# A change to a kernel

A Trainium2 kernel in raw Bass. Each change is traced through the code before it is run; then its result is given, and at the end why.

## The inputs

From the reference program:

~~~python
D_MODEL = 1024
BATCH = 1
SEQ = 1024
DEPTH = 2
N_META = 16
CONV_CH = 512
CONV_K = 31
ATT_HEADS = 8
HEAD_DIM = 64
ATT_WIDTH = ATT_HEADS * HEAD_DIM
IDX_HEADS = 8
IDX_DIM = 64
TOPK_MAX = 256
Q_BLOCK = 128
ROPE_THETA = 10000.0
AB_SPLIT_WIDTHS = (CONV_CH, CONV_CH, ATT_WIDTH, ATT_WIDTH, ATT_WIDTH, IDX_HEADS * IDX_DIM, IDX_DIM, IDX_HEADS)
RNN_WIDTH = 1280
RNN_BLOCKS = 10
RNN_BLOCK_W = RNN_WIDTH // RNN_BLOCKS
RNN_CONV_K = 4
RG_C = 8.0
N_GROUPS = 4
EXPERTS_PER_GROUP = 8
N_EXPERTS = N_GROUPS * EXPERTS_PER_GROUP
TOP_K_INNER = 2
D_EXPERT = 512
EXPERT_BLOCK = 128
LN_EPS = 1e-5
DN_ALPHA = (2 * DEPTH) ** 0.25
DN_BETA = (8 * DEPTH) ** -0.25
N_EVEN = (DEPTH + 1) // 2
N_ODD = DEPTH // 2
kernel_name = 'hybrid_conv_dsa_rglru_hmoe'
~~~

The reference program's inputs, by name, type and shape:

~~~text
x: float32 [1, 1024, 1024]
meta_tokens: float32 [16, 1024]
ab_w_in: float32 [1, 1024, 3144]
ab_conv_w: float32 [1, 31, 512]
ab_conv_b: float32 [1, 512]
ab_ln_g: float32 [1, 512]
ab_ln_b: float32 [1, 512]
ab_w_out: float32 [1, 1024, 1024]
c_w_in: float32 [1, 1024, 2560]
c_conv_w: float32 [1, 4, 1280]
c_conv_b: float32 [1, 1280]
c_gate_a_w: float32 [1, 10, 128, 128]
c_gate_a_b: float32 [1, 1280]
c_gate_x_w: float32 [1, 10, 128, 128]
c_gate_x_b: float32 [1, 1280]
c_lambda: float32 [1, 1280]
c_w_out: float32 [1, 1280, 1024]
moe_router_group_w: float32 [2, 1024, 4]
moe_router_group_b: float32 [2, 4]
moe_router_expert_w: float32 [2, 1024, 32]
moe_router_expert_b: float32 [2, 32]
moe_w_gate: float32 [2, 32, 1024, 512]
moe_w_up: float32 [2, 32, 1024, 512]
moe_w_down: float32 [2, 32, 512, 1024]
ln_mix_g: float32 [2, 1024]
ln_mix_b: float32 [2, 1024]
ln_ffn_g: float32 [2, 1024]
ln_ffn_b: float32 [2, 1024]
~~~

## The kernel

This version passes the check below. Parts that the changes do not touch are left out, as marked.

~~~python
from contextlib import ExitStack
import numpy as np
import concourse.bass as bass
from concourse import mybir
ALU = mybir.AluOpType
ACT = mybir.ActivationFunctionType
F32 = mybir.dt.float32
F32R = mybir.dt.float32r
BF16 = mybir.dt.bfloat16
I32 = mybir.dt.int32
U32 = mybir.dt.uint32
X = mybir.AxisListType.X
P = 128
D = 1024
KC = D // P
META = 16
SEQ = 1024
T = META + SEQ
TP = 1044
TC = TP // 3
# ... lines 21 to 25 left out
RNN = 1280
RT = RNN // P
# ... lines 28 to 32 left out
MAXB = -(-(2 * T + NE * (P - 1)) // P)
# ... lines 34 to 36 left out
INDEX_PAIRS = 3
# ... lines 38 to 47 left out
NPH, TPH = T // PH, TP // PH
# ... lines 49 to 72 left out
    def __init__(self, eng, sem, base=0):
        self.eng, self.sem, self.base, self.n = eng, sem, base, 0
# ... lines 75 to 78 left out
class Ctx:
# ... lines 80 to 92 left out
    def ps(self, name, shape):
        return self.stack.enter_context(self.nc.psum_tensor(name, shape, F32))
    def sem(self, name):
        self.sems.append(self.nc.alloc_semaphore(name))
        return self.sems[-1]
# ... lines 98 to 101 left out
def project_pairs(nc, name, hT_hi, hT_lo, w_d, pair0, loops, act_step, step, last_step, steps, store, extra,
                  weights, beside, beside_act, prefetch, behind_act, behind_pool):
    with Ctx(nc) as c:
# ... lines 105 to 107 left out
        ps = [c.ps(name + f"_ps{s}", [P, 3, 512]) for s in range(2)]
# ... lines 109 to 112 left out
        taken = [c.sem(name + f"_taken{s}") for s in range(2)]
# ... lines 114 to 142 left out
        def _(act):
            def split_hi(p, s):
                act.wait_ge(w_loaded[s], 16 * p + 16)
                act.wait_ge(mm_done[s], p)
                act.activation(w_hi[:, s, :], raw[:, s, :], ACT.Copy).then_inc(hi_done[s], 1)
            def take(kind, p, s):
                act.wait_ge(mm_done[s], p + 1)
                act.wait_ge(used, max(p, 1))
                act_step(act, kind, stages[:, p % 2, :, :], ps[s], s, p).then_inc(taken[s], 1)
            for s in range(2):
                act.sem_inc(taken[s], 1)
                act.sem_inc(hi_done[s], 1)
            beside_act(act, 0)
            for kind, (a, b) in enumerate(loops):
                for p in range(a, b):
                    for s in range(2):
                        if p + 1 < n_pairs:
                            split_hi(p + 1, s)
                        beside_act(act, 4 * p + 2 * s + 1)
                        if p + 1 < n_pairs or s == 0:
                            take(kind, p, s)
                        beside_act(act, 4 * p + 2 * s + 2)
            behind_act(act)
        def lows_and_steps(eng):
# ... lines 167 to 170 left out
            def work(kind, p, steps0):
# ... lines 172 to 174 left out
                for s in range(2):
                    eng.wait_ge(taken[s], p + 2)
# ... lines 177 to 197 left out
        def _(dve):
            beside(dve)
            dve.wait_ge(taken[0], n_pairs + 1)
            dve.wait_ge(mm_done[1], n_pairs)
            last_step(dve, stages[:, (n_pairs - 1) % 2, 0, :], ps[1][:, :, 0:TC], n_pairs - 1).then_inc(finished, 1)
            dve.wait_ge(finished, 1)
        @block.tensor
        def _(pe):
            with pe.Fori(0, n_pairs) as p:
                for s in range(2):
                    pe.wait_ge(lo_done[s], p + 1)
                    pe.wait_ge(taken[s], p + 1)
                    for j in range(3):
                        for k in range(KC):
                            a, m = slice(k * P, (k + 1) * P), slice(j * TC, (j + 1) * TC)
                            last = mm3(pe, ps[s][:, j, 0:TC], (w_hi[:, s, a], w_lo[:, s, a]),
                                       (hT_hi[:, k, m], hT_lo[:, k, m]), k == 0, k == KC - 1)
                    last.then_inc(mm_done[s], 1)
def rotary_pairs(nc, name, hT_hi, hT_lo, w_pairs_d, pair0, loops, cs, rot_d, rot0, glu=None, **kw):
# ... lines 217 to 222 left out
    def act_step(act, kind, stage, ps, s, p):
        fn = ACT.Sigmoid if kind and s == 0 else ACT.Copy
        return act.activation(stage[:, s, :].rearrange("p (j n) -> p j n", j=3), ps[:, :, 0:TC], fn)
    def step(eng, ch, kind, stage, t, p, between=None):
# ... lines 227 to 234 left out
        between()
# ... lines 236 to 238 left out
    def last_step(eng, gates, ps, p):
        tile = glu[:, (p - loops[0][1]) * TP:(p - loops[0][1] + 1) * TP].rearrange("p (r j n) -> p r j n", r=PH, j=3)
        return eng.tensor_tensor(tile, gates.rearrange("p (j n r) -> p r j n", j=3, r=PH), ps.rearrange("p j (n r) -> p r j n", r=PH), ALU.mult)
# ... lines 242 to 258 left out
def index_and_gates(nc, hT_d, hT_hi, hT_lo, w_d, cs, cos_d, sin_d, small, const, logits, rot_d, stage, score, qi, glu, weights, relu_out):
    ORDER_P = (2, 0, 1)
    TILES = [(p, s) for p in ORDER_P for s in range(2)] + [(PAIRS - EARLY_GATES + p, s) for p in range(EARLY_GATES) for s in range(2)]
    TILES += [(INDEX_PAIRS, s) for s in range(2)]
    NI, NT = 2 * INDEX_PAIRS, len(TILES)
# ... lines 264 to 267 left out
    with Ctx(nc) as c:
# ... lines 269 to 271 left out
        bank = c.ps("ix_banks", [P, 8, 512])
# ... lines 273 to 277 left out
        h_hi_done, h_lo_done, w_hi_done, w_lo_done, tile_mm, taken, turned, stored, cs_loaded, small_loaded, zeroed, chain = (
            c.sem("qki_" + n) for n in ("h_hi", "h_lo", "w_hi", "w_lo", "mm", "taken", "turned", "stored", "cs", "small", "zeroed", "chain"))
        gate_lo_done, gate_mm, gate_taken, gated = (c.sem("gate_" + n) for n in ("w_lo", "mm", "taken", "multiplied"))
# ... lines 281 to 344 left out
        def _(act):
            def w_high(n):
                act.wait_ge(w_loaded[n % 2], 16 * (n // 2 + 1))
                if n >= 2:
                    act.wait_ge(tile_mm, min(n - 1, NI))
# ... lines 350 to 355 left out
            def take(n):
                act.wait_ge(tile_mm, n + 1)
                if n >= 2:
                    act.wait_ge(turned, n // 2)
                    act.wait_ge(wi_mm, 1)
                act.activation(stage[:, n % 2, :].rearrange("p (j n) -> p j n", j=3), tile_ps[n % 2][:, :, 0:TC], ACT.Copy
                               ).then_inc(taken, 1)
            def take_gate(g, j):
# ... lines 364 to 368 left out
                act.activation(stage[:, g % 2, j * TC:(j + 1) * TC], bank[:, j, 0:TC], (ACT.Sigmoid, ACT.Copy)[g % 2]
# ... lines 370 to 392 left out
            for n in range(NI):
                take(n)
# ... lines 395 to 408 left out
            for n in range(len(SCORE_UNITS)):
# ... lines 410 to 412 left out
                if n == 3:
                    w_high(NT - 2)
                if n and gates_behind(n - 1) // KC > gates_behind(n - 2) // KC:
                    take_gate(LEAD_TILES, gates_behind(n - 1) // KC - 1)
                    if gates_behind(n - 1) == 3 * KC:
                        w_high(NT - 1)
        @block.vector
        def _(dve):
# ... lines 421 to 428 left out
            def rotate(i):
                cos, sin = cs[:, 0, :], cs[:, 1, :]
                dve.wait_ge(taken, 2 * i + 2)
# ... lines 432 to 507 left out
        def _(pool):
# ... lines 509 to 512 left out
            for n in range(NI, NT):
                gate_low(n)
        @block.tensor
        def _(pe):
            def product(n, out, k, j):
                a, m = slice(k * P, (k + 1) * P), slice(j * TC, (j + 1) * TC)
                return mm3(pe, out, (w_hi[:, n % 2, a], w_lo[:, n % 2, a]), (hT_hi[:, k, m], hT_lo[:, k, m]), k == 0, k == KC - 1)
            def gate_steps(ms):
                for m in ms:
                    g, j, k = m // (3 * KC), m // KC % 3, m % KC
                    if m % (3 * KC) == 0:
                        pe.wait_ge(gate_lo_done, g + 1)
                    if k == 0:
                        if g:
                            pe.wait_ge(gate_taken, bank_of(g - 1, j))
                        else:
                            pe.wait_ge(taken, NI - 1)
                    last = product(NI + g, bank[:, j, 0:TC], k, j)
                    if k == KC - 1:
                        last.then_inc(gate_mm, 1)
# ... lines 533 to 544 left out
            for k in range(KC):
                pe.wait_ge(h_lo_done, k + 1)
                for n in range(2):
                    if k == 0:
                        pe.wait_ge(w_lo_done, n + 1)
                    for j in range(3):
                        last = product(n, tile_ps[n][:, j, 0:TC], k, j)
                    if k == KC - 1:
                        last.then_inc(tile_mm, 1)
            for n in range(2, NI):
                pe.wait_ge(w_lo_done, n + 1)
                pe.wait_ge(taken, n - 1)
                for j in range(3):
                    for k in range(KC):
                        last = product(n, tile_ps[n % 2][:, j, 0:TC], k, j)
                last.then_inc(tile_mm, 1)
# ... lines 561 to 567 left out
            gate_steps(range(LEAD))
# ... lines 569 to 572 left out
            pe.wait_ge(taken, NI)
            for h in range(HEADS):
                o, q, a = side_ps[:, h * TAIL:(h + 1) * TAIL], qi[:, h, tok0(NB - 1):T], slice(CUT[-1], WIDTH[-1])
# ... lines 576 to 578 left out
            for n in range(len(SCORE_UNITS)):
                unit(n)
                gate_steps(range(LEAD + gates_behind(n - 1), LEAD + gates_behind(n)))
ON_ACT = (5, 7, 8)
class Keys:
# ... lines 584 to 587 left out
    def in_psum(self, c):
        ps = c.ps("key_ps", [P, 512])
        self.most, self.keep, self.bit = ps[:, 0:8], ps[:, 8:16].bitcast(U32), ps[:, 16:24].bitcast(U32)
# ... lines 591 to 619 left out
    def fix(self, ch, score, junk):
        dve = ch.eng
        for b in ON_ACT:
            n, w = PICKED.index(b), WIDTH[b]
            s, eq, cum = score[:, AT[b]:AT[b] + w], junk[:, 0:w], junk[:, T:T + w]
# ... lines 625 to 638 left out
VB = 7
VALUES_AFTER = {3: (0, 1), 4: (2, 3), 5: (4, 5, 6), 6: (7, 8)}
OUTER = 4
def project_v(nc, const, hT_hi, hT_lo, raw, loaded, first_chunk, v, score, keys, glu, glu_d, load_first):
    W = HEADS * HD
    with Ctx(nc) as c:
        own_hi, own_lo = c.sb("wv_hi", [P, KC - 1, W], F32R), c.sb("wv_lo", [P, KC - 1, W], F32R)
        hi, lo = ([one] + [own[:, k, :] for k in range(KC - 1)] for one, own in zip(first_chunk, (own_hi, own_lo)))
        z_, eq_, cum_ = c.sb("vs_z", [P, 2, T]), c.sb("vs_eq", [P, T]), c.sb("vs_cum", [P, T])
        masked = c.sb("masked", [P, 1])
        ones = lambda w: const[:, C_ONE:C_ONE + 1].broadcast_to([P, w])
        ps = [c.ps(f"v_ps{s}", [P, 512]) for s in range(VB)]
# ... lines 651 to 655 left out
        def halves(b, odd):
            n = toks(b)
            src = ps[b % VB][0:n, :].rearrange("p (t o d) -> p t o d", o=2, d=HD)[:, :, odd, :]
# ... lines 659 to 683 left out
        def _(pe):
            def product(b, k):
                m, n = slice(tok0(b), tok0(b) + toks(b)), toks(b)
                return mm3(pe, ps[b % VB][0:n, :], (hT_hi[:, k, m], hT_lo[:, k, m]), (hi[k], lo[k]), k == 0, k == KC - 1)
# ... lines 688 to 700 left out
        def _(act):
            def take(b):
                act.wait_ge(mm_done, b + 1)
                if b == 0:
                    act.wait_ge(v_zero, 1)
                for odd in range(2):
                    src, own, _ = halves(b, odd)
                    act.activation(own, src, ACT.Copy).then_inc(v_hi_done, 1)
# ... lines 709 to 723 left out
            for n in range(NPICK):
# ... lines 725 to 727 left out
                for b in VALUES_AFTER.get(n, ()):
                    if b < VB:
                        take(b)
            mask(NPICK - 1)
            for b in range(VB, NB):
                take(b)
# ... lines 734 to 788 left out
def denominator_at(n):
    t, g = divmod(n + 1 - DEN_AFTER - PAIR_END, PAIR_END)
# ... lines 791 to 812 left out
def attention_and_conv(nc, first, band_loaded, loaded, const, v, score, oT, glu4, cb, lnp, a_d, aT):
# ... lines 814 to 816 left out
    with Ctx(nc) as d:
        b_raw, raw, read_head, read_band = first
        qs, k_hi, k_lo = (d.sb(n, [P, 2, TP], F32R) for n in ("q_hi_lo", "k_hi", "k_lo"))
        sm, pr = d.sb("sm", [P, 2, T]), d.sb("pr", [P, 2, T])
# ... lines 821 to 830 left out
        s_ps = d.ps("s_ps", [P, 3 * 512])
        t_ps = [d.ps(f"t_ps{i}", [P, 512]) for i in range(2)]
        o_ps = [d.ps(f"o_ps{i}", [P, 512]) for i in range(2)]
        c_ps = d.ps("c_ps", [P, 512])
# ... lines 835 to 855 left out
        def groups(n, early):
            part = slice(0, EARLY_GROUPS) if early else slice(EARLY_GROUPS, None)
# ... lines 858 to 883 left out
        def _(pool):
            def split(h, part):
                s, j = h % 2, part // 2
                hi, lo, rows = ((qs, qs, slice(64, P)), (k_hi, k_lo, slice(0, P)))[j]
# ... lines 888 to 927 left out
        def _(pe):
            phase = const[:, C_PHASE:C_PHASE + P]
            def taps(ms):
                for m in ms:
                    g, r = divmod(m, BANDS)
                    if g < FIRST_TAPS // BANDS:
                        k, part = divmod(r, 2) if r < 2 * SHIFTS else (r - 2 * SHIFTS, 2)
                    else:
                        k, part = divmod(r, 3)
# ... lines 937 to 944 left out
                    w, a = slice(k * P, (k + 1) * P), slice(PAD - k, PAD - k + NPH)
# ... lines 946 to 1026 left out
        def _(act):
# ... lines 1028 to 1082 left out
            def o_lows(u):
                h, (m, q, _) = STEPS[UNITS[u][0]][0], rows_of(u)
                own, other = ((slice(0, HD), slice(HD, P)), (slice(HD, P), slice(0, HD)))[h % 2]
# ... lines 1086 to 1115 left out
        def _(dve):
# ... lines 1117 to 1134 left out
            def take_out(u):
                h, (m, q, blocks) = STEPS[UNITS[u][0]][0], rows_of(u)
                own, t = slice((h % 2) * HD, (h % 2 + 1) * HD), h // 2
                if m == 1:
                    dst = oT[own, t, 0:META].rearrange("p (i q) -> p i q", i=1)
                else:
                    dst = oT[own, t, META:T].rearrange("p (i q) -> p i q", q=P)[:, blocks[0] - 1:blocks[1]:blocks[1] - blocks[0], :]
# ... lines 1142 to 1211 left out
HALVES = (slice(0, 512), slice(512, 1024))
def layer_norm_rows(dve, ch, x, add_rows, between, stat, gb, q, out, out_free, var_done, root_done, normed, n):
    for j, a in enumerate(HALVES):
        if j:
            between()
# ... lines 1217 to 1229 left out
class Picks:
# ... lines 1231 to 1242 left out
    def choose(self, dve, link, const, logits, b, first, chosen):
# ... lines 1244 to 1258 left out
        if b == first:
# ... lines 1260 to 1264 left out
    def count(self, pe, out, b, first):
        last = pe.matmul(out, self.tri[:, 0, :], self.both[:, b, :], start=True, stop=b == first)
        if b > first:
            last = pe.matmul(out, self.tri[:, 1, :], self.run[:, b - 1, :], start=False, stop=True)
        return last
    def place(self, dve, link, const, work, ranks, B, first, read, nth, made):
# ... lines 1271 to 1280 left out
        for j in range(2):
            for b in range(B.start, B.stop):
                col = 2 * (first * NB + b) + j
# ... lines 1284 to 1288 left out
def mix_out(nc, name, const, srcs, w_d, resid_d, gb_d, wr_d, rb_d, h_d, sum_d, logits, picks, first, scratch=None):
    K = sum(n for _, n, _ in srcs)
    src_tiles, k0 = [], 0
    for arr, n, phased in srcs:
        src_tiles.append((arr, n, slice(k0, k0 + n), phased))
# ... lines 1294 to 1303 left out
    with Ctx(nc) as c:
# ... lines 1305 to 1311 left out
        y_ps2 = [c.ps(name + f"_y{s}", [P, 2, 512]) for s in range(2)]
        t_ps, l_ps, rank_ps = c.ps(name + "_t", [P, 2, 512]), c.ps(name + "_l", [P, 512]), c.ps(name + "_rk", [P, 512])
# ... lines 1314 to 1323 left out
        blocks, row0 = list(range(first, NB)), tok0(first)
# ... lines 1325 to 1340 left out
        def _(pool):
            for n, b in enumerate(blocks):
                pool.wait_ge(normed, 2 * n + 2)
                for dst in (h_d, sum_d):
# ... lines 1345 to 1373 left out
        def _(dve):
# ... lines 1375 to 1396 left out
            for n, b in enumerate(blocks):
# ... lines 1398 to 1400 left out
                def between():
                    if n >= 2:
                        dve.wait_ge(rank_mm, n - 1)
                        picks.place(dve, link, const, place_work, rank_ps[:, 0:NE], slice(b - 2, b - 1), first, rank_read, n - 1, placed)
# ... lines 1405 to 1413 left out
                layer_norm_rows(dve, ch, res, add_rows, between, stat, gb, q, h2[n % 2], out_free, var_done, root_done, normed, n + 1)
# ... lines 1415 to 1419 left out
                if n:
                    add_bias(n - 1)
                    picks.choose(dve, link, const, logits, b - 1, first, chosen)
            add_bias(N - 1)
            picks.choose(dve, link, const, logits, blocks[-1], first, chosen)
        @block.tensor
        def _(pe):
# ... lines 1427 to 1460 left out
            def rank(n):
# ... lines 1462 to 1464 left out
                picks.count(pe, rank_ps[:, 0:NE], blocks[n], first).then_inc(rank_mm, 1)
# ... lines 1466 to 1482 left out
BEFORE_CHANGE, BEHIND_CHANGE = slice(0, 2), slice(2, None)
SUM_CHUNKS, GAIN_CHUNK = (2, 3, 4, 5, 0), 1
class Sums:
    def __init__(self, c, name, raw, sum_d, gb_d, first, out0):
        self.raw, self.sum_d, self.gb_d, self.out0 = raw, sum_d, gb_d, out0
        self.blocks = list(range(first, NB))
# ... lines 1489 to 1502 left out
def experts(nc, name, const, picks, h_d, sum_d, wg_d, wu_d, wd_d, first, raw, sums):
    CH, NCH = EXPERT_CHUNK, EXPERT_CHUNKS
    nb = NB - first
    B = slice(first, NB)
    n_tok = T if first == 0 else SEQ
    with Ctx(nc) as c:
# ... lines 1509 to 1531 left out
        g_ps, u_ps = c.ps(name + "g", [P, 512]), c.ps(name + "u", [P, 512])
        y_ps, xt_ps, ht_ps = c.ps(name + "yp", [P, 2, 512]), c.ps(name + "xt", [P, 2, 512]), c.ps(name + "ht", [P, 512])
# ... lines 1534 to 1592 left out
        def _(pool):
            def gather(at, rows=x):
                return pool.indirect_dma_start(rows[:], None, h_d, bass.IndirectOffsetOnAxis(at.bitcast(U32), 0),
# ... lines 1596 to 1643 left out
        def _(act):
# ... lines 1645 to 1678 left out
            def last_turn(m):
# ... lines 1680 to 1687 left out
                for j, ps in enumerate((g_ps, u_ps)):
                    ins = act.activation(x[:, 512 * j:512 * j + 512], ps[:], ACT.Copy, scale=by_slot[:, bass.ds(m + 1, 1)])
# ... lines 1690 to 1716 left out
        def _(dve):
# ... lines 1718 to 1723 left out
            def route():
                early, late = slice(first, NB - LATE), slice(NB - LATE, NB)
# ... lines 1726 to 1740 left out
                picks.place(dve, link, const, (sel, at_r, at_i), xt_ps[:, 0, 0:LATE * NE], late, first, rank_read, 1, placed)
# ... lines 1742 to 1757 left out
            def gate_values():
# ... lines 1759 to 1765 left out
                if first == 0:
# ... lines 1767 to 1840 left out
        def _(pe):
# ... lines 1842 to 1858 left out
            def up(i, g):
                ps = (g_ps, u_ps)[i // 2]
                pe.wait_ge(lo_done[i], g + 1)
                for k in range(4 * (i % 2), 4 * (i % 2) + 4):
                    a = slice((k % 4) * FE, (k % 4 + 1) * FE)
                    last = mm3(pe, ps[:], (x_hi[:, k, :], x_lo[:, k, :]), (w_hi[:, i, a], w_lo[:, i, a]),
                               k == 0, k == KC - 1)
                last.then_inc(used[i], 1)
            def first_gate():
                def cols(k):
                    return k // 4, slice((k % 4) * FE, (k % 4 + 1) * FE)
# ... lines 1870 to 1884 left out
            def down(g, beside=None):
# ... lines 1886 to 1888 left out
                for i in WD:
                    pe.wait_ge(lo_done[i], g + 1)
                    for k in (2 * i - 8, 2 * i - 7):
                        for j in range(2):
                            a = slice((k % 2) * D + j * 512, (k % 2) * D + j * 512 + 512)
# ... lines 1894 to 1898 left out
            def last_down(m):
                pe.wait_ge(h_lo_done, m + 2)
                for k in range(FE // P):
# ... lines 1902 to 1904 left out
                    for j, ps in enumerate((g_ps, u_ps)):
                        a = slice((k % 2) * D + j * 512, (k % 2) * D + j * 512 + 512)
                        last = mm3(pe, ps[:], (x_hi[:, k, :], x_lo[:, k, :]), (w_hi[:, i, a], w_lo[:, i, a]), k == 0, k == 3)
# ... lines 1908 to 1922 left out
            for n in range(LATE):
                last = picks.count(pe, xt_ps[:, 0, n * NE:(n + 1) * NE], NB - LATE + n, first)
# ... lines 1925 to 1928 left out
            for j in range(2):
                pe.wait_ge(hot_b, j + 1)
                for b in range(first, NB - LATE):
                    slots(j, b, j == 0 and b == first, False)
# ... lines 1933 to 1946 left out
            for j in range(2):
                pe.wait_ge(hot_g, j + 1)
                pe.wait_ge(wide_done, j + 1)
                for b in range(first, NB):
                    last = pe.matmul(y_ps[:, 0, 0:MAXB], is_pf[:, j, b, :], is_g[:, j, b, :], start=j == 0 and b == first,
# ... lines 1952 to 1965 left out
BLOCKS_OF = [sum(tok0(b) < (j + 1) * TC for b in range(NB)) for j in range(3)]
STEPS_BEHIND = {5: 4, 6: 4, 7: 4, 8: TILE_STEPS - 12}
class OddTiles:
    def __init__(self, c, raw):
        self.raw = raw
        self.w_hi, self.w_lo = (c.sb("odd_w_" + n, [P, 2, KC * P], F32R, side=RIGHT) for n in ("hi", "lo"))
        self.bank = c.ps("odd_banks", [P, 8, 512])
        self.ps = [self.bank[:, 3 * s:3 * s + 3, :] for s in range(2)]
        self.w_loaded = [c.sem(f"odd_w_loaded{s}") for s in range(2)]
        self.hi_done, self.lo_done, self.tile_mm = (c.sem("odd_" + n) for n in ("hi", "lo", "mm"))
    def split_hi(self, act, n):
        act.wait_ge(self.w_loaded[n % 2], 16 * (n // 2 + 1))
        if n >= 2:
            act.wait_ge(self.tile_mm, n - 1)
        act.activation(self.w_hi[:, n % 2, :], self.raw[:, n % 2, :], ACT.Copy).then_inc(self.hi_done, 1)
# ... lines 1981 to 1984 left out
    def step(self, pe, n, i, hT_hi, hT_lo):
        j, k = divmod(i, KC)
        w, m = slice(k * P, (k + 1) * P), slice(j * TC, (j + 1) * TC)
        return mm3(pe, self.ps[n % 2][:, j, 0:TC], (self.w_hi[:, n % 2, w], self.w_lo[:, n % 2, w]),
                   (hT_hi[:, k, m], hT_lo[:, k, m]), k == 0, k == KC - 1)
def combine(nc, name, const, sums, out_d, hT_hi, hT_lo, beside=None, odd=None):
# ... lines 1991 to 1993 left out
    with Ctx(nc) as c:
        stat = c.sb(name + "st", [P, N, 18])
        g_ps = odd.bank[:, 6:8, :] if turned else c.ps(name + "g", [P, 2, 512])
        t_ps = [odd.bank[:, 2 + 2 * s:4 + 2 * s, :] for s in range(TURN_SETS)] if turned else [c.ps(name + "t", [P, 2, 512])]
# ... lines 1998 to 2021 left out
        def _(dve):
# ... lines 2023 to 2038 left out
                if n == N - 1 and not turned:
                    dve.wait_ge(gained, N)
                    dve.wait_ge(bias_in, 1)
                    dve.tensor_tensor(x(n), x(n), t_ps[0][:].rearrange("p a n -> p (a n)"), ALU.add).then_inc(last_normed, 1)
            def low(n):
                dve.wait_ge(hi_d, n + 1)
                dve.tensor_tensor(hT(hT_lo, n), turns(n), hT(hT_hi, n).bitcast(F32), ALU.subtract).then_inc(lo_d, 1)
            if turned:
                dve.memset(hT_hi[:, :, T:TP].bitcast(F32), 0.0).then_inc(padded, 1)
                dve.memset(hT_lo[:, :, T:TP].bitcast(F32), 0.0).then_inc(padded, 1)
            for n in range(N + 4):
                if n < N:
                    stats(n)
                if 1 <= n <= N:
                    scale(n - 1)
                if n == 2:
                    dve.wait_ge(gain_in, 1)
                if 2 <= n <= N + 1:
                    gain(n - 2)
                if turned and n >= 4:
                    low(n - 4)
            if turned:
                dve.wait_ge(padded, 2)
                dve.wait_ge(lo_d, N)
        @block.scalar
        def _(act):
            def root(n):
                act.wait_ge(var_done, n + 1)
                act.activation(col(n, 15), col(n, 14), ACT.Sqrt).then_inc(root_done, 1)
            def centre(n):
                act.wait_ge(scales, n + 1)
                act.activation(x(n), x(n), ACT.Identity, bias=col(n, 17), scale=col(n, 16)).then_inc(centred, 1)
            def high(n):
                act.wait_ge(t_mm, n + 1)
                act.activation(hT(hT_hi, n), turns(n), ACT.Copy).then_inc(hi_d, 1)
            act.wait_ge(sums.gains_loaded, 32)
            act.activation(g_ps[:].rearrange("p a n -> p (a n)"), sums.gain(0), ACT.Copy).then_inc(gain_in, 1)
            if not turned:
                act.activation(t_ps[0][:].rearrange("p a n -> p (a n)"), sums.gain(1), ACT.Copy).then_inc(bias_in, 1)
            for n in range(N + 3):
                if n < N:
                    root(n)
                if 1 <= n <= N:
                    centre(n - 1)
                if turned and n in (5, N):
                    odd.split_hi(act, n // N)
                if turned and n >= 3:
                    high(n - 3)
        @block.gpsimd
        def _(pool):
            pool.wait_ge(sums.gains_loaded, 32)
            n_here = N if turned else N - 1
            for n in range(n_here):
                pool.wait_ge(gained, n + 1)
                pool.tensor_tensor(x(n), x(n), sums.gain(1)[0:toks(blocks[n]), :], ALU.add).then_inc(normed, 1)
                if turned and n in (4, N - 1):
                    odd.split_lo(pool, n // (N - 1))
            pool.wait_ge(normed, n_here)
            if turned:
                pool.wait_ge(odd.lo_done, 2)
        if turned:
            @block.tensor
            def _(pe):
                for n in range(N):
                    q = toks(blocks[n])
                    pe.wait_ge(normed, n + 1)
                    if n >= TURN_SETS:
                        pe.wait_ge(lo_d, n - TURN_SETS + 1)
                    for k in range(KC):
                        last = pe.transpose(t_ps[n % TURN_SETS][:, k // 4, (k % 4) * P:(k % 4) * P + q], x(n)[:, k * P:(k + 1) * P],
                                            const[0:q, C_ID:C_ID + q])
                    last.then_inc(t_mm, 1)
                    for i in range(sum(STEPS_BEHIND.get(m, 0) for m in range(n)), sum(STEPS_BEHIND.get(m, 0) for m in range(n + 1))):
                        if i == 0:
                            pe.wait_ge(odd.lo_done, 1)
                        if i % KC == 0:
                            pe.wait_ge(lo_d, BLOCKS_OF[i // KC])
                        if i == 2 * KC:
                            pe.wait_ge(padded, 2)
                        last = odd.step(pe, 0, i, hT_hi, hT_lo)
# ... lines 2119 to 2125 stand in the diff
    with Ctx(nc) as c:
        xr = c.sb("xr", [P, 2, RCONV - 1 + TP])
# ... lines 2128 to 2133 stand in the diff
            c.sem("rg_" + n) for n in ("cd", "mm", "sg", "ad", "ed", "sq", "ix", "h", "y"))
        block = c.block()
        @block.sync
        def _(sp):
            for n, (t, s) in enumerate(ODD_TILES):
                if n >= 2:
                    sp.wait_ge(lo_done, n - 1)
                    sp.dma_start(odd.raw[:, n % 2, :], w_pairs_d[t, :, s, :]).then_inc(odd.w_loaded[n % 2], 16)
# ... lines 2142 to 2158 stand in the diff
                    pe.wait_ge(wab_loaded, 16)
                if i == 0:
                    pe.wait_ge(conv_d, t + 1)
                u = t * NU + i
                if u >= 2:
                    pe.wait_ge(sig_d, u - 1)
                pe.matmul(g_ps[u % 2][:, 0:n], wab[:, j * RT + t, :], xc[:, t % 2, a0:a0 + n], start=True, stop=True
                          ).then_inc(gate_mm, 1)
            for n in range(1, NT):
                project(n)
        @block.scalar
        def _(act):
            def split_hi(n):
                odd.split_hi(act, n)
            def take(n):
                t, s = ODD_TILES[n]
                act.wait_ge(tile_mm, n + 1)
                src = ps[n % 2][:, :, 0:TC]
                if s:
                    if t >= 2:
                        act.wait_ge(conv_d, t - 1)
                    act.activation(xr[:, t % 2, RCONV - 1:].rearrange("p (j n) -> p j n", j=3), src, ACT.Copy).then_inc(taken, 1)
                else:
                    act.activation(gate[:, t, :].rearrange("p (j n) -> p j n", j=3), src, ACT.Gelu_apprx_tanh).then_inc(taken, 1)
            def sigmoids(t):
                if t >= 2:
                    act.wait_ge(h_d, t - 1)
                for i, (j, a0, n) in enumerate(GATE_UNITS):
                    u = t * NU + i
                    act.wait_ge(gate_mm, u + 1)
                    dst, col = ((rr, B_A), (ii, B_X))[j]
                    act.activation(dst[:, t % 2, a0:a0 + n], g_ps[u % 2][:, 0:n], ACT.Sigmoid, bias=rp[:, col + t:col + t + 1]
                                   ).then_inc(sig_d, 1)
            def decays(t):
                s = t % 2
                act.wait_ge(sig_d, NU * (t + 1))
                if t >= 2:
                    act.wait_ge(y_d, t - 1)
                act.activation(tt[:, s, :], rr[:, s, :], ACT.Tanh, scale=sp8[:, t:t + 1]).then_inc(act_d, 1)
                act.activation(a[:, s, :], rr[:, s, :], ACT.Exp, scale=sp8[:, RT + t:RT + t + 1]).then_inc(act_d, 1)
                act.wait_ge(act_d, 3 * t + 2)
                act.activation(rr[:, s, :], rr[:, s, :], ACT.Exp, scale=sp8[:, 2 * RT + t:2 * RT + t + 1]).then_inc(act_d, 1)
            def root(t):
                act.wait_ge(e_d, t + 1)
                act.activation(tt[:, t % 2, :], tt[:, t % 2, :], ACT.Sqrt).then_inc(sq_d, 1)
            take(0)
            lam = rp[:, LAM:LAM + RT]
            act.activation(sp_[:, 0:RT], lam, ACT.Abs).then_inc(lam_d, 1)
            act.activation(sp_[:, 2 * RT:3 * RT], lam, ACT.Relu, scale=-1.0).then_inc(lam_d, 1)
            act.wait_ge(lam_d, 1)
            act.activation(sp_[:, RT:2 * RT], sp_[:, 0:RT], ACT.Exp, scale=-1.0).then_inc(lam_d, 1)
            act.wait_ge(lam_d, 3)
# ... lines 2211 to 2228 stand in the diff
            def split_lo(n):
                odd.split_lo(dve, n)
            def conv(t):
                s = t % 2
                tile = 0 if t == 0 else 2 * t - 1
                dve.wait_ge(taken, tile + 1)
                if t >= 2:
                    dve.wait_ge(ix_d, t - 1)
                    dve.wait_ge(gate_mm, NU * (t - 1))
                for j in range(RCONV):
                    src, wj = xr[:, s, j:j + T], rp[:, CW + RT * j + t:CW + RT * j + t + 1]
                    if j == 0:
                        ins = dve.tensor_scalar(xc[:, s, :], src, wj, rp[:, CB + t:CB + t + 1], ALU.mult, ALU.add)
                    else:
                        ins = dve.scalar_tensor_tensor(xc[:, s, :], src, wj, xc[:, s, :], ALU.mult, ALU.add)
                    if j < RCONV - 1:
                        ch.link(ins)
                ins.then_inc(conv_d, 1)
            def scan(t):
                s = t % 2
                dve.wait_ge(ix_d, t + 1)
                dve.wait_ge(sq_d, t + 1)
                ch.link(dve.tensor_tensor(ii[:, s, :], ii[:, s, :], tt[:, s, :], ALU.mult))
                dve.tensor_tensor_scan(tt[:, s, :], a[:, s, :], ii[:, s, :], 0.0, ALU.mult, ALU.add).then_inc(h_d, 1)
            dve.memset(xr[:, :, 0:RCONV - 1], 0.0).then_inc(zero_d, 1)
            dve.wait_ge(zero_d, 1)
            conv(0)
            dve.wait_ge(lam_d, 4)
            ch.link(dve.tensor_tensor(sp_[:, RT:2 * RT], sp_[:, 0:RT], sp_[:, 2 * RT:3 * RT], ALU.add))
            for n, by in enumerate((8.0, -8.0, -16.0)):
                dve.tensor_scalar(sp8[:, n * RT:(n + 1) * RT], sp_[:, RT:2 * RT], by, None, ALU.mult).then_inc(neg_d, 1)
            split_lo(2)
            for t in range(RT):
                if t + 1 < RT:
                    split_lo(2 * t + 3)
                    conv(t + 1)
                dve.wait_ge(act_d, 3 * t + 3)
                dve.scalar_tensor_tensor(tt[:, t % 2, :], rr[:, t % 2, :], 1.0, tt[:, t % 2, :], ALU.add, ALU.mult).then_inc(e_d, 1)
# ... lines 2267 to 2272 stand in the diff
                pool.wait_ge(sig_d, NU * (t + 1))
                pool.wait_ge(conv_d, t + 1)
# ... lines 2275 to 2288 stand in the diff
    h1_d, h2_d, h3_d = dram("h1", (T, D)), dram("h2", (T, D)), dram("h3", (SEQ, D))
    s1_d, s3_d = dram("sum1", (T, D)), dram("sum3", (SEQ, D))
    glu_d, a_d = dram("glu_rows", (CONV_CH, PH, TPH)), dram("conv_rows", (CONV_CH, PH, NPH))
    with Ctx(nc) as g:
        const = g.sb("const", [P, C_ALL])
        cb, lnp, rp = g.sb("conv_b", [P, CG]), g.sb("lnp", [P, 2 * CG]), g.sb("rp", [P, 8 * RT])
        logits = g.sb("logits", [P, NB, NL])
        wv_loaded = [g.sem(f"wv_loaded{k}") for k in range(KC)]
        band_loaded, qk_loaded = [g.sem(f"band_loaded{i}") for i in range(BAND_RING)], g.sem("qk_loaded")
        with Ctx(nc) as c:
            glu = c.sb("glu", [P, CG * TPH])
            score, keys = c.sb("score", [P, AT[-1]]), Keys(c)
            glu4 = glu[:].rearrange("p (g n) -> p g n", g=CG)
            aT = glu[:, 0:CT * T].rearrange("p (t x) -> p t x", t=CT)
            with Ctx(nc) as x:
                pre = x.sb("pre", [P, BAND_RING * SHIFTS * P + 2 * TP], side=RIGHT)
                wv_raw = pre[:, 0:KC * HEADS * HD].rearrange("p (k n) -> p k n", k=KC)
                first = first_loads(pre, rot_d, A["conv_band"], band_loaded, qk_loaded)
                def load_first(sp):
                    _, _, load_head, load_band = first
                    load_band(sp, 0)
                    load_head(sp, 0)
                    load_band(sp, 1)
                with Ctx(nc) as d:
                    hT_hi, hT_lo = d.sb("hT_hi", [P, KC, TP], F32R), d.sb("hT_lo", [P, KC, TP], F32R)
                    with Ctx(nc) as e:
                        cs = e.sb("cos_sin", [P, 2, TP], side=RIGHT)
                        weights = [e.sb("qki_w_raw", [P, 2, KC * P], side=RIGHT)] + [
                            e.sb("qki_w_" + n, [P, 2, KC * P], F32R, side=RIGHT) for n in ("hi", "lo")]
                        with Ctx(nc) as f:
                            qi = f.sb("qi", [P, HEADS, TP], F32R, side=RIGHT)
                            stage, relu_out = (pre[:, a * TP:(a + 2) * TP].rearrange("p (s n) -> p s n", s=2) for a in (0, 2))
                            small = [(const, A["const"]), (cb, A["conv_b"]), (lnp, A["conv_ln"]), (rp, A["rg_params"])]
                            index_and_gates(nc, A["hT"], hT_hi, hT_lo, A["w_even"], cs, A["cos"], A["sin"], small, const, logits, rot_d, stage,
                                            score, qi, glu, weights, relu_out)
                        keys.in_psum(d)
                        wv_first, wv_split = [d.sb("wv_first_" + n, [P, HEADS * HD], F32R) for n in ("hi", "lo")], e.sem("wv_split")
                        bit_step, counted, act_counted = e.sem("bit_step"), e.sem("key_counted"), e.sem("act_counted")
                        junk, act_junk = e.sb("key_junk", [P, 2 * T]), e.sb("act_junk", [P, sum(WIDTH[b] for b in ON_ACT)], BF16)
                        def count_beside(act, place):
                            for i in range(sum(ROUNDS_AT[:place]), sum(ROUNDS_AT[:place + 1])):
                                keys.count_on_act(act, i, bit_step, act_counted, score, act_junk)
                        def value_high(act):
                            act.wait_ge(wv_loaded[0], 16)
                            act.activation(wv_first[0][:], wv_raw[:, 0, :], ACT.Copy).then_inc(wv_split, 1)
                        def value_low(pool):
                            pool.wait_ge(wv_split, 1)
                            pool.tensor_tensor(wv_first[1][:], wv_raw[:, 0, :], wv_first[0][:].bitcast(F32), ALU.subtract).then_inc(wv_split, 1)
                            pool.wait_ge(wv_split, 2)
                        def search_beside(dve):
                            keys.fix(keys.search(dve, bit_step, counted, act_counted, score, junk), score, junk)
                        def load_wv(sp):
                            for k in range(KC):
                                sp.dma_start(wv_raw[:, k, :], A["wv"][k * P:(k + 1) * P, :]).then_inc(wv_loaded[k], 16)
                        rotary_pairs(nc, "qkg", hT_hi, hT_lo, A["w_even"], INDEX_PAIRS, [(0, PAIRS - INDEX_PAIRS - GLU_PAIRS),
                                     (PAIRS - INDEX_PAIRS - GLU_PAIRS, PAIRS - INDEX_PAIRS - EARLY_GATES)],
                                     cs, rot_d, ROT_Q, glu, weights=weights, beside=search_beside,
                                     beside_act=count_beside, prefetch=load_wv,
                                     behind_act=value_high, behind_pool=value_low)
                    v = x.sb("v_hi_lo", [P, NB, HEADS, 2 * HD], F32R, side=RIGHT)
                    project_v(nc, const, hT_hi, hT_lo, wv_raw, wv_loaded, [one[:] for one in wv_first], v, score, keys, glu, glu_d, load_first)
                oT = c.sb("oT", [P, 4, T])
                attention_and_conv(nc, first, band_loaded, qk_loaded, const, v, score, oT, glu4, cb, lnp, a_d, aT)
            picks = Picks(g)
            mix_out(nc, "m0", const, [(aT, CT, True), (oT, 4, False)], A["w_out0"],
                    A["h0"], A["ln_mix0"], A["wr0"], A["rb0"], h1_d, s1_d, logits, picks, 0, score[:, 0:4 * D])
        with Ctx(nc) as c:
            with Ctx(nc) as d:
                with Ctx(nc) as e:
                    raw = e.sb("e0raw", [P, EXPERT_CHUNKS, EXPERT_CHUNK])
                    sums = Sums(e, "c0", raw, s1_d, A["ln_ffn0"], 0, 0)
                    experts(nc, "e0", const, picks, h1_d, s1_d, A["moe_w_gate"][0], A["moe_w_up"][0], A["moe_w_down"][0], 0, raw, sums)
                    hT_hi, hT_lo = d.sb("h2T_hi", [P, KC, TP], F32R, side=RIGHT), d.sb("h2T_lo", [P, KC, TP], F32R, side=RIGHT)
                    odd_raw, wab = d.sb("odd_w_raw", [P, 2, KC * P], side=RIGHT), d.sb("rg_w", [P, 2 * RT, P], side=RIGHT)
                    odd, wab_loaded = OddTiles(d, odd_raw), d.sem("rg_wl")
                    def load_odd(sp):
                        for n, (t, s) in enumerate(ODD_TILES[:2]):
                            sp.dma_start(odd_raw[:, n, :], A["w_odd"][t, :, s, :]).then_inc(odd.w_loaded[n], 16)
                        sp.dma_start(wab[:], A["w_rg"]).then_inc(wab_loaded, 16)
                    combine(nc, "c0", const, sums, h2_d, hT_hi, hT_lo, beside=load_odd, odd=odd)
                gate = c.sb("gate", [P, RT, TP])
                gated_recurrence(nc, const, hT_hi, hT_lo, A["w_odd"], odd, wab, wab_loaded, rp, gate)
            mix_out(nc, "m1", const, [(gate, RT, False)], A["w_out1"], h2_d, A["ln_mix1"], A["wr1"], A["rb1"],
# ... lines 2372 to 2377 left out
def lay_out(i):
# ... lines 2379 to 2381 left out
    hT[:, :T] = h0.T
# ... lines 2383 to 2396 left out
    w_odd = np.stack([np.stack([tile(cin[:, t * P:(t + 1) * P]), tile(cin[:, RNN + t * P:RNN + (t + 1) * P])], axis=1)
                      for t in range(RT)])
# ... lines 2399 to 2401 left out
    cols = lambda m: np.ascontiguousarray(m.reshape(-1, P).T)
# ... lines 2403 to 2413 left out
    for first in range(2):
        for b in range(first, NB):
            for j in range(2):
                at = 2 * (first * NB + b) + j
                const[:, C_PAIR + at] = np.where(r < toks(b), 2 * (tok0(b) - tok0(first)) - UNUSED, 0)
                const[:, C_LOW + at] = np.where(r < toks(b), 2 * r + j, 0)
    const[:, C_PHASE:C_PHASE + P] = r[:, None] // GC == r[None, :] // GC
    by_group = lambda m: np.tile(m.reshape(CG, GC).T, (PH, 1))
# ... lines 2422 to 2428 left out
    A = {
# ... lines 2430 to 2455 left out
~~~

## The check

Each version is built for the chip and then run in the instruction-level simulator with its race detector on. The run must end, and the outputs must be finite and agree with the reference within bounds. A version can fail by a data race, a semaphore race, a deadlock, NaN or inf, wrong values, a read of memory that it has not written, or a refusal by the build. The simulator fills memory that was never written with NaN and refuses most reads of bytes that still belong to an earlier tile.

## Change 1, to the kernel above

~~~diff
--- before.py
+++ after.py
@@ -2119,7 +2119,13 @@
                 last.then_inc(odd.tile_mm, 1)
 ODD_TILES = [(0, 1)] + [tile for t in range(RT) for tile in ((t + 1, 1), (t, 0)) if tile[0] < RT]
 GATE_UNITS = [(j, a0, min(TC, T - a0)) for j in range(2) for a0 in range(0, T, TC)]
-GATE_EVERY, FIRST_GATE = 2, 12
+GATE_EVERY, FIRST_GATE, LAST_GATE = 2, 12, 42
+def gate_steps(n):
+    if n == len(ODD_TILES) - 2:
+        return RT - 1, LAST_GATE
+    if n == len(ODD_TILES) - 1 or n > 1 and n % 2 == 0:
+        return None, 0
+    return n // 2, FIRST_GATE if n == 1 else 0
 def gated_recurrence(nc, const, hT_hi, hT_lo, w_pairs_d, odd, wab, wab_loaded, rp, gate):
     B_A, B_X, LAM, CB, CW = 0, RT, 2 * RT, 3 * RT, 4 * RT
     NT, NU = len(ODD_TILES), len(GATE_UNITS)
@@ -2128,6 +2134,7 @@
         xc, a, tt, rr, ii = (c.sb("rg_" + n, [P, 2, T]) for n in ("xc", "a", "t", "r", "i"))
         sp_, sp8 = c.sb("rg_sp", [P, 3 * RT]), const[:, C_PHASE:C_PHASE + 3 * RT]
         ps, lo_done, tile_mm, taken = odd.ps, odd.lo_done, odd.tile_mm, c.sem("odd_taken")
+        last_third, third_taken, last_out = c.sem("odd_third"), c.sem("odd_third_taken"), c.sem("rg_last_out")
         g_ps = [odd.bank[:, 6 + s, :] for s in range(2)]
         lam_d, neg_d, zero_d, chain = (c.sem("rg_" + n) for n in ("lam", "neg", "z", "ch"))
         conv_d, gate_mm, sig_d, act_d, e_d, sq_d, ix_d, h_d, y_d = (
@@ -2142,17 +2149,20 @@
         @block.tensor
         def _(pe):
             def project(n):
-                t = 0 if n == 1 else n // 2 if n % 2 else None
+                t, first = gate_steps(n)
                 pe.wait_ge(lo_done, n + 1)
                 if n >= 2:
                     pe.wait_ge(taken, n - 1)
                 for j in range(3):
                     for k in range(KC):
                         last = odd.step(pe, n, j * KC + k, hT_hi, hT_lo)
-                        i, between = divmod(j * KC + k + 1 - (FIRST_GATE if t == 0 else 0), 1 if n == NT - 1 else GATE_EVERY)
+                        i, between = divmod(j * KC + k + 1 - first, GATE_EVERY)
                         if t is not None and between == 0 and 1 <= i <= NU:
                             gate_unit(t, i - 1)
-                last.then_inc(tile_mm, 1)
+                    if n == NT - 1:
+                        last.then_inc(last_third, 1)
+                if n < NT - 1:
+                    last.then_inc(tile_mm, 1)
             def gate_unit(t, i):
                 j, a0, n = GATE_UNITS[i]
                 if t == 0 and i == 0:
@@ -2211,18 +2221,22 @@
             act.activation(sp_[:, 0:RT], sp_[:, RT:2 * RT], ACT.Ln, bias=1.0).then_inc(lam_d, 1)
             split_hi(2)
             act.wait_ge(neg_d, 3)
-            for t in range(RT):
+            for t in range(RT - 1):
                 if t:
                     take(2 * t)
-                    if t + 1 < RT:
-                        split_hi(2 * t + 2)
+                    split_hi(2 * t + 2)
                 sigmoids(t)
-                if t + 1 < RT:
-                    take(2 * t + 1)
-                    split_hi(2 * t + 3)
+                take(2 * t + 1)
+                split_hi(2 * t + 3)
                 decays(t)
                 root(t)
-            take(NT - 1)
+            sigmoids(RT - 1)
+            decays(RT - 1)
+            root(RT - 1)
+            take(NT - 2)
+            for j in range(3):
+                act.wait_ge(last_third, j + 1)
+                act.activation(gate[:, RT - 1, j * TC:(j + 1) * TC], ps[(NT - 1) % 2][:, j, 0:TC], ACT.Gelu_apprx_tanh).then_inc(third_taken, 1)
         @block.vector
         def _(dve):
             ch = Chain(dve, chain)
@@ -2267,6 +2281,12 @@
                 scan(t)
                 if t + 2 < RT:
                     split_lo(2 * t + 4)
+            dve.wait_ge(h_d, RT)
+            for j in range(3):
+                m = slice(j * TC, min((j + 1) * TC, T))
+                dve.wait_ge(third_taken, j + 1)
+                dve.tensor_tensor(gate[:, RT - 1, m], tt[:, (RT - 1) % 2, m], gate[:, RT - 1, m], ALU.mult).then_inc(last_out, 1)
+            dve.wait_ge(last_out, 3)
         @block.gpsimd
         def _(pool):
             def gated(t):
@@ -2275,14 +2295,15 @@
                 pool.tensor_tensor(ii[:, t % 2, :], ii[:, t % 2, :], xc[:, t % 2, :], ALU.mult).then_inc(ix_d, 1)
             def out(t):
                 pool.wait_ge(h_d, t + 1)
-                pool.wait_ge(taken, min(2 * t + 3, NT))
+                pool.wait_ge(taken, 2 * t + 3)
                 pool.tensor_tensor(gate[:, t, 0:T], tt[:, t % 2, :], gate[:, t, 0:T], ALU.mult).then_inc(y_d, 1)
             gated(0)
             for t in range(RT):
                 if t + 1 < RT:
                     gated(t + 1)
-                out(t)
-            pool.wait_ge(y_d, RT)
+                if t < RT - 1:
+                    out(t)
+            pool.wait_ge(y_d, RT - 1)
 def trunk(nc, A, out):
     dram = lambda n, s, d=F32: nc.dram_tensor(n, s, d).ap()
     rot_d = dram("rot", (ROT_PAIRS, 4, 2, 32, TP))
~~~

### Trace

1. The hunks, in order.
 - Hunk 1 adds `LAST_GATE = 42` and `gate_steps(n)`, which choose the t and the first step of the gate units placed inside a projection.
 - Hunk 2 adds the semaphores `last_third`, `third_taken` and `last_out`.
 - Hunk 3 (PE) takes `t, first` from `gate_steps`, fixes the spacing at `GATE_EVERY`, and makes the last tile increment `last_third` per third instead of `tile_mm`.
 - Hunk 4 (ACT) shortens the loop to `range(RT - 1)`, then runs sigmoids, decays and root for t=9, `take(NT - 2)`, and three Gelu thirds into `gate[:, 9, ...]` from `ps[1]`.
 - Hunk 5 (DVE) adds three multiplies into `gate[:, 9, m]`, between waits on `h_d`, `third_taken` and `last_out`.
 - Hunk 6 (Pool) drops `out(9)`, simplifies the `taken` wait, and ends on `y_d` 9.

2. Constants. RT = 1280 // 128 = 10 and KC = 8. `ODD_TILES` starts (0,1), (1,1), (0,0), (2,1), (1,0) and ends n=17: (9,1), n=18: (8,0), n=19: (9,0). NT = 20. `GATE_UNITS` has two values of j times a0 = 0, 348, 696, with widths 348, 348, 344, so NU = 6. `gate_mm` should reach 60 in total.

3. `gate_steps` by hand.
 - n=1: not 18, not 19, not even above 1, so it returns (0, 12).
 - n=2: (None, 0).
 - n=3: (1, 0).
 - n=17: (8, 0).
 - n=18: `len(ODD_TILES) - 2` is 18, so it returns (9, 42).
 - n=19: (None, 0).
 The units of t=9 thus move from tile 19 to tile 18.

4. Placement of the units. `i, between = divmod(j * KC + k + 1 - first, GATE_EVERY)`, with j in 0..2 and k in 0..7, so the step number j*8+k+1 runs 1..24.
 - n=1, first 12: steps 14, 16, ..., 24 give i = 1..6 with remainder 0. All six units are issued, the last at step 24.
 - n=3, first 0: steps 2, 4, ..., 12 give i = 1..6.
 - n=17: the same, for t=8. `gate_mm` is then 9 * 6 = 54.
 - n=18, first 42: step 1 gives -41 and divmod (-21, 1); step 2 gives -40 and (-20, 0); step 12 gives -30 and (-15, 0); step 24 gives -18 and (-9, 0). The guard `1 <= i <= NU` is false at every step. The smallest step giving i = 1 would be 44, and a tile has only 24.

5. Could the units of t=9 be issued elsewhere? `gate_unit` is called only in `project`, and after its definition stands only `for n in range(1, NT): project(n)`. Tile 19 returns t None, where the old code issued the six units at steps 1..6 because the divisor was 1. No other increment of `gate_mm` is printed, and the `matmul(g_ps[...]).then_inc(gate_mm, 1)` sits inside `gate_unit`. The recurrence function's PE code is complete between the diff and the listing. `gate_mm` therefore ends at 54.

6. Who waits for more? ACT's `sigmoids(RT - 1)`: `h_d` of 8 is required first, then `u = 9 * 6 + 0 = 54` and `act.wait_ge(gate_mm, 55)`. This cannot be met. DVE's `conv(9)` asks only for `gate_mm` 48, so it passes.

7. Does execution reach that wait? ACT at t=8 performs `take(16)`, `split_hi(18)`, `sigmoids(8)`, `take(17)`, `split_hi(19)`, `decays(8)`, `root(8)`. `split_hi(19)` needs `tile_mm` 18, given by tiles 0..17. `taken` is then 18. `root(8)` needs `e_d` 9 from DVE, which has `act_d` 27 from `decays(8)`. At t=8 DVE first does `split_lo(19)` and `conv(9)`; conv needs `taken` 18, `ix_d` 8 and `gate_mm` 48, all met. No earlier block appears on this path.

8. Effects on the other engines. PE's `project(19)` needs `lo_done` 20 and `taken` 18, both met, so PE finishes and `last_third` reaches 3. ACT stays at 55 and never reaches `decays(9)`, so `act_d` stays at 27; DVE at t=9 waits for `act_d` 30. Pool's `gated(9)` waits for `sig_d` 60 while it stands at 54. `take(18)` is behind the stuck wait, so `taken` 19 never comes either. ACT, Pool and DVE wait forever at these waits.

9. Do the new last-tile accesses raise an earlier fault? PE writes bank 3+j of set 1 per third and ACT reads it after `last_third` j+1. PE is then in bank 4 or 5 while ACT reads an earlier third, and the Trainium skill's PSUM page sets collisions per bank and quadrant, so different banks are clean. The increment is attached to the matmul ending the third, which that page takes as completion. Tile 17's data in set 1 was read by `take(17)`, and `pe.wait_ge(taken, 18)` closes the reuse.

10. The DVE thirds cover m = 0:348, 348:696, 696:1040. They read `gate` written by ACT under `third_taken` j+1, and `tt[:, 1]` from `scan(9)` under `h_d` 10. The in-place write has identical input and output elements, both operands in SBUF. `last_out` 3 closes the block. Pool's `out(t)` for t ≤ 8 touches other rows of `gate`; the largest `taken` wait is 19, which `take(18)` would supply. `split_hi` never asks `tile_mm` above 18, and the highest `take`, `take(18)`, asks 19, given by tiles 0..18, so removing tile 19's increment starves nobody.

11. Could `take(18)` placed after `root(9)` make a cycle even with the units present? PE's tile 19 needs `taken` 18 only, and `decays(9)` needs `y_d` 8 from `out(7)`, which needs `taken` 17. Pool issues `gated(9)` before `out(8)`, so there is no cycle there. The ordering closes; the missing units are the sole fault found.

12. Weighing: the thirds, banks and semaphore pairs of the new tail hold. The offset 42 exceeds the 24 steps of a tile, so the six gate matmuls for t=9 are never emitted on any schedule. ACT is expected to wait at `gate_mm` ≥ 55 with the count at 54, and the run to end in a hang.

Verdict before the run: it deadlocks (chance of passing: 2 in 100).

### Result

The version deadlocked.

~~~text
DeadlockException: Deadlock detected!
simulate(): machine quiescent with 12 timeline(s) still parked — deadlock:
  The program has branches, so an instruction said to be still to come may never run.
  Core 0: ACT is stuck at I-12574 (Activation, kernel.py:2200): rg_mm (Sem120) is 54 and must be >= 55. Everything found on this core that adds to it has run; PE I-12095 (Matmult, kernel.py:2175) is the last in program order.
  Core 0: PL is stuck at I-12875 (EventSemaphore, just before kernel.py:2295): rg_sg (Sem127) is 54 and must be >= 60. ACT I-12574 (Activation, kernel.py:2200) would add 1, but ACT is stuck at it; 5 more instructions would add to it.
  Core 0: DVE is stuck at I-12807 (TensorScalarPtr, kernel.py:2280): rg_ad (Sem128) is 27 and must be >= 30. ACT I-12587 (Activat
~~~

## Trying a fix

Step 4 found it: with `LAST_GATE` at 42 no step of tile 18 issues a gate unit, so `rg_mm` stays at 54 against ACT's 55; `rg_sg` 54 of 60 and `rg_ad` 27 of 30 follow. An offset of 12 puts the six units at steps 14 to 24.

~~~diff
--- before.py
+++ after.py
@@ -2120,5 +2120,5 @@
 ODD_TILES = [(0, 1)] + [tile for t in range(RT) for tile in ((t + 1, 1), (t, 0)) if tile[0] < RT]
 GATE_UNITS = [(j, a0, min(TC, T - a0)) for j in range(2) for a0 in range(0, T, TC)]
-GATE_EVERY, FIRST_GATE, LAST_GATE = 2, 12, 42
+GATE_EVERY, FIRST_GATE, LAST_GATE = 2, 12, 12
 def gate_steps(n):
     if n == len(ODD_TILES) - 2:
~~~

`gate_mm` now reaches 60 inside tile 18. The first unit needs `conv_d` 10, which rests on `take(17)` and not on tile 18; later units need `sig_d` up to 58 from `sigmoids(9)`, which ACT runs before `take(NT - 2)`. No cycle appears. The remaining risk is the new tail, hidden until now: the thirds, `last_out` and Pool's end. Its waits seem to cover every access, and no memory is added. Chance of passing: 92 in 100.

The patched version passed the check.

The run confirms that with the offset 12 the program ends with right values and no race reported, in the new tail as well; the patched version was not run on a chip. The patch cures the fault and keeps the units of t=9 in tile 18. A smaller offset, such as 0, would also fit six units into the 24 steps; 12 puts the last one at the last step. Nothing of the change is given up.

## Why change 1 failed

The rule that decides is arithmetic in the code. Six units, `GATE_EVERY` steps apart, fit into a tile's 24 steps only while the offset is at most 12, and a unit that the guard `1 <= i <= NU` drops is not made up later. Before the change the units of t=9 stood in tile 19, with offset 0 and a divisor of 1 there, so steps 1 to 6 issued all of them.

A chip would hang too, since the increments do not exist in the program; the Trainium skill's page "Debugging Trainium Hangs" lists unsatisfiable semaphore waits as a cause of hangs.

The trace in hindsight. The forecast before the run was right. Step 4 decided it, with step 5 excluding another place for the units and step 6 giving the wait that cannot be met. The message also bears out steps 7 and 8 on the waits at which ACT, Pool and DVE stand. The clearance of the new tail in steps 9 to 11 was not tested by the failing run, in which ACT and DVE never reach their parts of it; the patched version's pass in the simulator supports it there.

To carry over. When instructions are emitted under a guard computed from an offset and a step count, put the first and last step into the formula for each moved group, and compare the number emitted with the count that its waits need.
